# A change to a kernel

A Trainium2 kernel in raw Bass. Each change is traced through the code before it is run; then its result is given, and at the end why.

## The inputs

From the reference program:

~~~python
D_MODEL = 2048
BATCH = 1
SEQ = 256
DEPTH = 1
CHUNK = 64
EPS = 1e-6
GLA_HEADS = 4
GLA_WIDTH = D_MODEL // 2
GLA_DV = GLA_WIDTH // GLA_HEADS
GLA_DK = GLA_DV // 2
GLA_QK = GLA_HEADS * GLA_DK
GLA_GATE_RANK = 16
GLA_TAU = 16.0
MLSTM_HEADS = 4
MLSTM_WIDTH = D_MODEL - GLA_WIDTH
MLSTM_DV = MLSTM_WIDTH // MLSTM_HEADS
MLSTM_DK = MLSTM_DV // 2
MLSTM_QK = MLSTM_HEADS * MLSTM_DK
CONV_WIDTH = 4
IN_SPLITS = (GLA_QK, GLA_QK, GLA_WIDTH, GLA_WIDTH, GLA_GATE_RANK,
             MLSTM_QK, MLSTM_QK, MLSTM_WIDTH, MLSTM_WIDTH, MLSTM_HEADS, MLSTM_HEADS)
IN_COLS = sum(IN_SPLITS)
PEER_HEADS = 8
N_KEYS = 128
N_EXPERTS = N_KEYS * N_KEYS
PEER_QDIM = 256
PEER_TOPK = 16
PEER_BLOCK = 128
PLE_DIM = 256
kernel_name = "hybrid_gla_mlstm_peer_ple"
_drawn_inputs = setup_inputs
def setup_inputs(seed: int = 0) -> dict:
    key = jax.random.key(seed)
    ks = jax.random.split(key, 24)
    f32 = jnp.float32
    def nrm(k, shape, scale):
        return jax.random.normal(k, shape, f32) * scale
    def gain(k, shape):
        return 1.0 + 0.02 * jax.random.normal(k, shape, f32)
    return {
        "x": nrm(ks[0], (BATCH, SEQ, D_MODEL), 1.0),
        "p": nrm(ks[1], (DEPTH, BATCH, SEQ, PLE_DIM), 1.0),
        "norm_mix": gain(ks[2], (DEPTH, D_MODEL)),
        "w_in": nrm(ks[3], (DEPTH, D_MODEL, IN_COLS), D_MODEL ** -0.5),
        "gla_gate_up": nrm(ks[4], (DEPTH, GLA_GATE_RANK, GLA_QK), GLA_GATE_RANK ** -0.5),
        "gla_gate_bias": nrm(ks[5], (DEPTH, GLA_QK), 0.1),
        "gla_norm": gain(ks[6], (DEPTH, GLA_WIDTH)),
        "mlstm_conv_w": nrm(ks[7], (DEPTH, CONV_WIDTH, 2 * MLSTM_QK), CONV_WIDTH ** -0.5),
        "mlstm_conv_b": nrm(ks[8], (DEPTH, 2 * MLSTM_QK), 0.02),
        "mlstm_igate_bias": nrm(ks[9], (DEPTH, MLSTM_HEADS), 0.1),
        "mlstm_fgate_bias": 3.0 + 3.0 * jax.random.uniform(ks[10], (DEPTH, MLSTM_HEADS), f32),
        "mlstm_norm": gain(ks[11], (DEPTH, MLSTM_WIDTH)),
        "w_out": nrm(ks[12], (DEPTH, GLA_WIDTH + MLSTM_WIDTH, D_MODEL), (GLA_WIDTH + MLSTM_WIDTH) ** -0.5),
        "norm_ffn": gain(ks[13], (DEPTH, D_MODEL)),
        "peer_query": nrm(ks[14], (DEPTH, D_MODEL, PEER_HEADS * PEER_QDIM), D_MODEL ** -0.5),
        "peer_sub_keys": nrm(ks[15], (DEPTH, PEER_HEADS, 2, N_KEYS, PEER_QDIM // 2), (PEER_QDIM // 2) ** -0.5),
        "peer_u": nrm(ks[16], (DEPTH, N_EXPERTS, D_MODEL), D_MODEL ** -0.5),
        "peer_v": nrm(ks[17], (DEPTH, N_EXPERTS, D_MODEL), 0.5),
        "norm_ple": gain(ks[18], (DEPTH, D_MODEL)),
        "w_ple": nrm(ks[19], (DEPTH, PLE_DIM, D_MODEL), PLE_DIM ** -0.5),
        "w_ple_gate": nrm(ks[20], (DEPTH, D_MODEL, D_MODEL), D_MODEL ** -0.5),
        "norm_final": gain(ks[21], (D_MODEL,)),
    }
def setup_inputs(seed=0):
    import zlib
    import numpy as np
    out = dict(_drawn_inputs(seed))
    spreads = {}
    factors = {'gla_norm': 24.06,
     'mlstm_conv_b': 3.103,
     'mlstm_igate_bias': 64.0,
     'mlstm_norm': 26.463,
     'norm_ple': 200.0,
     'norm_final': 21.194,
     'norm_ffn': 9.271}
    for name, (base, spread) in spreads.items():
        noise = np.random.default_rng([zlib.crc32(name.encode()), seed]).standard_normal(out[name].shape)
        drawn = base * np.exp(spread * noise) if base else spread * noise
        out[name] = __import__('jax').numpy.asarray(drawn.astype(out[name].dtype))
    for name, factor in factors.items():
        out[name] = (out[name] * factor).astype(out[name].dtype)
    return out
~~~

## The kernel

This version passes the check below. Parts that the changes do not touch are left out, as marked.

~~~python
from contextlib import ExitStack
import concourse.bass as bass
from concourse import mybir
F32 = mybir.dt.float32
F32R = mybir.dt.float32r
BF16 = mybir.dt.bfloat16
I32 = mybir.dt.int32
U32 = mybir.dt.uint32
U8 = mybir.dt.uint8
ALU = mybir.AluOpType
ACT = mybir.ActivationFunctionType
AXX = mybir.AxisListType.X
P = 128
def build(nc, x, p, norm_mix, w_in, gate_up, gate_bias, gla_norm, conv_w, conv_b, ig_bias, fg_bias,
          mlstm_norm, w_out, norm_ffn, peer_query, sub_keys, peer_u, peer_v, norm_ple, w_ple,
          w_ple_gate, norm_final, out):
    _, S, D = x.shape
    NB = S // P
    KT = D // P
    CW = 512
    NQ = 4
    KQ = KT // NQ
# ... lines 23 to 31 left out
    PH, NK = sub_keys.shape[1], sub_keys.shape[3]
    TOPK = 16
    G = NB * PH
    PLE = p.shape[3]
    LEVELS = P.bit_length() - 1
    DEEP = 4
# ... lines 38 to 43 left out
    NA = (GLR + GATES - C2) // CW
    ND = D // CW
    gB, gG = NA, NA + ND
    def slices(w):
        v = w.rearrange("(q k p) n -> q p k n", k=KQ, p=P)
        return [v[q] for q in range(NQ)]
    ctx = ExitStack()
    with ctx:
        KB = 1024
        def at(name, shape, dt, off):
            return nc.alloc_sbuf_tensor_at(name, shape, dt, offset=off)
        base, top = 16512, 229344
        used = [base]
        def next_to(name, shape, dt):
# ... lines 58 to 61 left out
            t = at(name, shape, dt, used[0])
# ... lines 63 to 67 left out
        w_hi_gate = at("w_hi_gate", [P, 2, KQ, CW], F32R, base + 16 * KB)
        w_lo_gate = at("w_lo_gate", [P, 2, KQ, CW], F32R, base + 32 * KB)
        sc = at("sc", [P, G, 2 * NK], F32, base + 16 * KB)
        raw = next_to("raw", [P, NQ, KQ, CW], F32)
        off_w = used[0]
        w_hi = next_to("w_hi", [P, 2, KQ, CW], F32R)
        w_lo = next_to("w_lo", [P, 2, KQ, CW], F32R)
        v_ring = at("v_ring", [P, DEEP, D], F32, off_w)
        t_hi_gate = at("t_hi_gate", [P, KT, S], F32R, off_w)
        t_lo_gate = at("t_lo_gate", [P, KT, S], F32R, off_w + 16 * KB)
        conv = at("conv", [P, 2 * H, S], F32, used[0])
# ... lines 79 to 85 left out
        diag = next_to("diag", [P, DEEP, P], F32)
        stat = next_to("stat", [P, 64], F32)
        nwt = next_to("nwt", [P, 8], F32)
        scope = used[0]
# ... lines 90 to 94 left out
        mo = at("mo", [P, NB, W2], F32, off_q)
# ... lines 96 to 104 left out
        stx2 = at("stx2", [P, H, P], F32, used[0])
# ... lines 106 to 113 left out
        stack = at("stack", [NPAR, P], F32, off_q)
        wsm = at("wsm", [P, KT, NSM], F32, off_q + 16 * KB)
        wsm_hl = at("wsm_hl", [P, KT, 2 * NSM], F32R, off_q + 18 * KB)
        it_i = at("it_i", [P, P], I32, off_q + 22 * KB)
        it_p = at("it_p", [P, P], I32, off_q + 22 * KB + 512)
        it_x = at("it_x", [P, P], I32, off_q + 23 * KB)
        it_s = at("it_s", [P, P], I32, off_q + 23 * KB + 512)
        it_u = at("it_u", [P, P], F32, off_q + 22 * KB)
        used[0] = scope
        xn2 = next_to("xn2", [P, NB, D], F32)
        off_tq = used[0]
        t_q = next_to("t_q", [P, KT, S], F32)
# ... lines 126 to 132 stand in the diff
        hn = u_ring[:, 2:4, :]
        off_qt = used[0]
        qt = next_to("qt", [P, 4, S], F32)
        pin = at("pin", [P, NB, PLE], F32, off_qt)
        pt = at("pt", [P, PLE // P, S], F32, off_qt + 2 * KB)
        ple23 = at("ple23", [P, 2, NB, CW], F32, used[0])
        keyst = next_to("keyst", [P, 2 * PH, P], F32)
        s2 = next_to("s2", [P, 2, NK], F32)
        wk = next_to("wk", [P, 2, NK], F32)
# ... lines 142 to 168 left out
        def sem(name):
            return ctx.enter_context(nc.semaphore(name))
        x_in = [sem(f"x_in{b}") for b in range(NB)]
        par_in, wsm_in, gup_in, gb_in = sem("par_in"), sem("wsm_in"), sem("gup_in"), sem("gb_in")
        keys_in, nffn_in, nfin_in, p_in, wple_in = (sem(n) for n in ("keys_in", "nffn_in", "nfin_in", "p_in", "wple_in"))
        raw_in = [sem(f"raw_in{q}") for q in range(NQ)]
        hi_done, lo_done, slice_used = sem("hi_done"), sem("lo_done"), sem("slice_used")
        acc_free = [sem(f"acc_free{i}") for i in range(2)]
        mix_ready = sem("mix_ready")
        mix_free = [sem(f"mix_free{i}") for i in range(2)]
        const_ready, mask_ready = sem("const_ready"), sem("mask_ready")
        tf_ready, thi_done, tlo_done = sem("tf_ready"), sem("thi_done"), sem("tlo_done")
        ssq_ready, var_ready, sqrt_ready = sem("ssq_ready"), sem("var_ready"), sem("sqrt_ready")
        src_ready = sem("src_ready")
        smw_hi, smw_lo, sm_ready, smt_ready = sem("smw_hi"), sem("smw_lo"), sem("sm_ready"), sem("smt_ready")
        abs_ready, softp = sem("abs_ready"), sem("softp")
        diff_ready, decay_ready, qk_ready = sem("diff_ready"), sem("decay_ready"), sem("qk_ready")
        st_ready = sem("st_ready")
        hsq_ready, hvar_ready, hsqrt_ready = sem("hsq_ready"), sem("hvar_ready"), sem("hsqrt_ready")
        tap0_ready, conv_ready, silu_ready, rows_ready = (
            sem(n) for n in ("tap0_ready", "conv_ready", "silu_ready", "rows_ready"))
        out_copied = sem("out_copied")
# ... lines 191 to 197 stand in the diff
        xn2_ready, h_ready, h_chunk = sem("xn2_ready"), sem("h_ready"), sem("h_chunk")
        idx_ready, idx_taken, idx_moved = sem("idx_ready"), sem("idx_taken"), sem("idx_moved")
        u_in = [sem(f"u_in{i}") for i in range(DEEP)]
        v_in = [sem(f"v_in{i}") for i in range(DEEP)]
        v_free_dve = sem("v_free_dve")
        u_free, v_free = sem("u_free"), sem("v_free")
        top_ready, gelu_ready, w_ready, diag_ready = sem("top_ready"), sem("gelu_ready"), sem("w_ready"), sem("diag_ready")
        exp_ready = sem("exp_ready")
        peer_ready, peer_taken = sem("peer_ready"), sem("peer_taken")
        pt_ready, ple_ready, gate_ready, gate_last = sem("pt_ready"), sem("ple_ready"), sem("gate_ready"), sem("gate_last")
        out_ready = [sem(f"out_ready{b}") for b in range(NB)]
        out_done = sem("out_done")
# ... lines 210 to 214 left out
        names += ["pt"] + [f"pl{c}" for c in range(ND)] + [f"tG{i}" for i in range(4)]
# ... lines 216 to 224 left out
        def take_mix(pe, name):
# ... lines 226 to 228 left out
            elif m >= 2:
# ... lines 230 to 238 left out
        def staged(phase, i):
            return t_q[:, 4 * i:4 * i + 4, :] if phase == "Q" else tfp[:, i % 2, :, :]
        dve_picks = range(DEEP - 1, TOPK, DEEP)
        pe_picks = [k for k in range(TOPK) if k not in dve_picks]
        def free_before(k):
            return DEEP + (G - 1) * TOPK + pe_picks.index(k - DEEP) + 1
        L0 = 11
        PH_NO = {"A": 0, "B": 1, "G": 2}
        EARLY = 6
        def tokens_of(phase):
# ... lines 249 to 254 stand in the diff
            return acc[1][:, (hh % 2) * CW:(hh % 2 + 1) * CW]
        def qt_of(hh):
            return qt[:, 2 * (hh % 2):2 * (hh % 2) + 2, :]
        with nc.Block() as block:
            @block.sync
            def _(sp):
                for b in range(NB):
                    sp.dma_start(h[:, b, :], x[0, b * P:(b + 1) * P, :]).then_inc(x_in[b], 16)
                sp.wait_ge(par_in, 16 * 8)
                sp.wait_ge(wsm_in, 32)
                def stream(w, g0, n, col0):
                    quarter = slices(w)
                    def chunk(g, col):
                        for q in range(NQ):
                            if not (isinstance(g, int) and g == 0):
                                sp.wait_ge(lo_done, g * NQ + q - NQ + 1)
                            sp.dma_start(raw[:, q, :, :], quarter[q][:, :, col]).then_inc(raw_in[q], 16)
                    first = 1 if g0 == 0 else 0
                    if first:
                        chunk(0, slice(col0, col0 + CW))
                    with sp.Fori(first, n) as c:
                        chunk(c + g0, bass.ds(c * CW + col0, CW))
                stream(w_in[0], 0, 2, 0)
                stream(w_in[0], 2, 2, C2)
                stream(w_in[0], 4, 2, 2 * GQK)
# ... lines 280 to 304 stand in the diff
                stream(w_ple_gate[0], gG + 1, ND - 1, CW)
                for b in range(NB):
                    sp.wait_ge(out_ready[b], 1)
                    sp.dma_start(out[0, b * P:(b + 1) * P, :], hn[:, b, :]).then_inc(out_done, 16)
                sp.wait_ge(out_done, 16 * NB)
            @block.gpsimd
            def _(pool):
                nc.gpsimd.memset(ident[:, :], 0.0)
                pool.drain()
                nc.gpsimd.affine_select(out=ident[:, :], in_=ident[:, :], compare_op=ALU.not_equal, fill=1.0,
                                        base=0, pattern=[[-1, P]], channel_multiplier=1)
                nc.gpsimd.iota(it_i[:, :], pattern=[[1, P]], base=0, channel_multiplier=0)
                nc.gpsimd.iota(it_p[:, :], pattern=[[0, P]], base=0, channel_multiplier=1)
# ... lines 318 to 323 left out
                nc.gpsimd.affine_select(out=cbias[:, :], in_=cbias[:, :], compare_op=ALU.is_ge, fill=BIG,
                                        base=0, pattern=[[1, P]], channel_multiplier=-1)
                nc.gpsimd.affine_select(out=sel[:, :, :], in_=sel[:, :, :], compare_op=ALU.not_equal, fill=1.0,
                                        base=0, pattern=[[-1, H], [0, P]], channel_multiplier=1)
                pool.drain().then_inc(const_ready, 1)
                pool.wait_ge(tlo_done, 8)
                pool.dma_start(keys[:, :, :], sub_keys[0].rearrange("h t k d -> k (h t) d")).then_inc(keys_in, 16)
                pool.dma_start(nrow[:, :], norm_ffn[0].partition_broadcast(P)).then_inc(nffn_in, 16)
                nc.gpsimd.iota(ti[:, 0, :], pattern=[[1, TOPK]], base=0, channel_multiplier=0)
# ... lines 333 to 338 left out
                def step(g, e, up, down, lead=0, last=False):
                    if down:
                        pool.wait_ge(idx_taken, g)
                        tock(0)
                        nc.gpsimd.tensor_copy(idxv[:, e, :], idxu[:, 1 - e, :]).then_inc(idx_moved, 1)
                    if up:
                        pool.wait_ge(idx_ready, g + 1)
                        tock(1)
                        nc.gpsimd.tensor_copy(idxu[:, e, :], idxn[:, :]).then_inc(idx_taken, 1)
                        pool.wait_ge(idx_taken, g + 1)
                        tock(2)
# ... lines 350 to 360 stand in the diff
                                u_ring[:, k % DEEP, :], None, u_rows,
                                bass.IndirectOffsetOnAxis(idxu[:, e, k:k + 1], 0)).then_inc(u_in[k % DEEP], 16)
                        if down and i >= lead:
                            k = i - lead
                            if not last or k < DEEP:
                                pool.wait_ge(v_free, (g - 1) * TOPK + k + 1)
                            elif k in dve_picks:
                                pool.wait_ge(v_free_dve, k // DEEP)
                            else:
                                pool.wait_ge(v_free, free_before(k))
                            nc.gpsimd.tensor_tensor(tick[:, 2 * k + 1:2 * k + 2], tick[:, 2 * TOPK + 4:2 * TOPK + 5], tick[:, 2 * TOPK + 5:2 * TOPK + 6], ALU.add)
                            nc.gpsimd.indirect_dma_start(
                                v_ring[:, k % DEEP, :], None, v_rows,
                                bass.IndirectOffsetOnAxis(idxv[:, e, k:k + 1], 0)).then_inc(v_in[k % DEEP], 16)
# ... lines 375 to 386 left out
            def _(act):
                def rms_square(src, junk, phase_no, b):
                    act.activation(junk, src, ACT.Square, accum_out=stat[:, 2 * phase_no + b:2 * phase_no + b + 1]).then_inc(ssq_ready, 1)
                def rms_sqrt(n, lo, hi):
                    act.wait_ge(var_ready, n)
                    act.activation(stat[:, 16 + lo:16 + hi], stat[:, 8 + lo:8 + hi], ACT.Sqrt).then_inc(sqrt_ready, 1)
                def t_hi_part(phase, items=range(4)):
                    no = PH_NO[phase]
                    for i in items:
                        act.wait_ge(tf_ready, 4 * no + i + 1)
# ... lines 397 to 403 stand in the diff
                def copy_out(g, dst, func, scale=1.0):
                    act.wait_ge(slice_used, NQ * (g + 1))
                    act.activation(dst, acc_view(g), func, scale=scale).then_inc(acc_free[g % 2], 1)
                def acc_view(g):
                    if g < 4:
                        return acc[g % 2][:, :].rearrange("p (s t) -> p s t", t=S)
                    return acc[g % 2][:, :].rearrange("p (b n) -> p b n", n=CW)
                def rows(dst0, vec, n):
                    act.dma_start(stack[dst0:dst0 + n, :], vec).then_inc(par_in, 16)
# ... lines 413 to 426 left out
                for b in range(NB):
                    act.wait_ge(x_in[b], 16)
                    rms_square(h[:, b, :], y[:, b, :], 0, b)
# ... lines 430 to 514 left out
                        if g * NQ + q >= 2:
                            split_hi(g * NQ + q)
                        if q == 1 and g >= 1:
                            put_out(g - 1)
                        act_slot(g * NQ + q)
                split_hi(NQ * gB)
                put_out(NA - 1)
                split_hi(NQ * gB + 1)
                t_hi_part("B", (2, 3))
                for s in range(NQ * gB + 2, NQ * gG):
                    split_hi(s)
                act.wait_ge(h_ready, NB)
                for b in range(NB):
                    rms_square(h[:, b, :], xn2[:, b, :], 1, b)
                rms_sqrt(3, 2, 4)
                def take_query(hh):
                    act.wait_ge(q_ready, hh + 1)
                    if hh >= 2:
                        act.wait_ge(score_ready, hh - 1)
                    act.activation(qt_of(hh), q_bank(hh).rearrange("p (a t) -> p a t", t=S), ACT.Copy).then_inc(qt_ready, 1)
                def softmax_top(g):
                    act.wait_ge(top_ready, g + 1)
                    act.activation(ex[:, :], topc[:, :], ACT.Exp, bias=esm[:, 0:1], accum_out=esm[:, 1:2]).then_inc(exp_ready, 1)
                def gelu_of(g):
                    act.wait_ge(u_free, DEEP + TOPK * (g + 1))
                    act.activation(act_a[:, :], dots[:, :], ACT.Gelu_apprx_tanh).then_inc(gelu_ready, 1)
                def diags(g, picks=range(TOPK)):
                    if picks[0] == 0:
                        act.wait_ge(w_ready, g + 1)
                    for k in picks:
                        act.wait_ge(v_free, g * TOPK + k + 1)
                        act.activation(diag[:, k % DEEP, :], ident[:, :], ACT.Copy, scale=wgt[:, k:k + 1]).then_inc(diag_ready, 1)
# ... lines 547 to 551 left out
                for hh in range(1, EARLY):
                    take_query(hh)
                gelu_of(0)
                for g in range(1, 1 + PH - EARLY):
# ... lines 556 to 559 left out
                with act.Fori(1 + PH - EARLY, G - 1) as g:
# ... lines 561 to 565 left out
                for c in range(ND - 1):
                    diags(G - 2, range(4 * c + 4, 4 * c + 8))
                    if c < ND - 2:
                        take_ple(c)
                gelu_of(G - 1)
                take_ple(ND - 2)
                take_ple(ND - 1)
                act.drain().then_inc(ple_ready, ND)
                act.wait_ge(w_ready, G)
                for k in pe_picks:
                    act.wait_ge(v_free, (G - 1) * TOPK + k + 1 if k < DEEP else free_before(k))
                    act.activation(diag[:, k % DEEP, :], ident[:, :], ACT.Copy, scale=wgt[:, k:k + 1]).then_inc(diag_ready, 1)
                split_hi(NQ * gG)
                split_hi(NQ * gG + 1)
# ... lines 580 to 583 left out
                def gate(c):
                    if c >= 2:
                        act.wait_ge(h_ready, 2 * NB + c - 1)
                    act.wait_ge(slice_used, NQ * (gG + c + 1))
                    for b in range(NB):
                        ins = act.activation(gt[:, c % 2, b, :], acc_view(gG + c)[:, b, :], ACT.Sigmoid, scale=stat[:, 20 + b:21 + b])
                    ins.then_inc(acc_free[(gG + c) % 2], 1)
                    act.drain().then_inc(gate_ready, 1)
                for g in range(gG, gG + ND):
                    for q in range(NQ):
                        if g * NQ + q >= NQ * gG + 2:
                            split_hi(g * NQ + q)
                        if (g, q) == (gG, 2):
                            act.wait_ge(h_ready, 2 * NB)
                            for b in range(NB):
                                rms_square(h[:, b, :], junk_g[b], 2, b)
                        if (g, q) == (gG, 3):
                            rms_sqrt(4, 4, 6)
                        if q == 1 and g == gG + 1:
                            act.wait_ge(rs_ready, 1)
                        if q == 1 and g > gG:
                            gate(g - gG - 1)
                act.wait_ge(h_ready, 2 * NB + ND - 1)
                for b in range(NB):
                    act.activation(junk_g[b][:, 0:3 * CW], h[:, b, 0:3 * CW], ACT.Square, accum_out=stat[:, 24 + b:25 + b]).then_inc(ssq_ready, 1)
                act.wait_ge(slice_used, NQ * (gG + ND))
                for b in range(NB):
                    act.activation(gt[:, (ND - 1) % 2, b, :], acc_view(gG + ND - 1)[:, b, :], ACT.Sigmoid,
                                   scale=stat[:, 20 + b:21 + b]).then_inc(gate_last, 1)
                for b in range(NB):
                    act.wait_ge(h_ready, 2 * NB + ND + b)
# ... lines 615 to 619 left out
            def _(dve):
# ... lines 621 to 638 left out
                def t_scale(phase, gain, i):
# ... lines 640 to 645 left out
                    w_done = tq_ready if phase == "Q" else tf_ready
# ... lines 647 to 649 left out
                def t_lo_part(phase, i):
                    dve.wait_ge(thi_done, 4 * PH_NO[phase] + i + 1)
                    hi, lo = tokens_of(phase)
                    V.tensor_tensor(part(lo, phase, i), staged(phase, i), part(hi, phase, i).bitcast(F32),
                                    ALU.subtract).then_inc(tlo_done, 1)
                def split_lo(s):
                    q = s % NQ
                    dve.wait_ge(hi_done, s + 1)
                    if s >= 2:
                        dve.wait_ge(slice_used, s - 1)
                    hi, lo = weights_of(s)
                    V.tensor_tensor(lo[:, s % 2, :, :], raw[:, q, :, :], hi[:, s % 2, :, :].bitcast(F32),
                                    ALU.subtract).then_inc(lo_done, 1)
                dve.wait_ge(const_ready, 1)
                dve.drain().then_inc(u_free, DEEP)
                dve.drain().then_inc(v_free, DEEP)
# ... lines 666 to 880 left out
                split_lo(NQ * gB)
# ... lines 882 to 884 left out
                split_lo(NQ * gB + 1)
# ... lines 886 to 889 left out
                def add_chunk(c):
                    g = gB + c
                    dve.wait_ge(slice_used, NQ * (g + 1))
# ... lines 893 to 898 left out
                for g in range(gB, gG):
                    for q in range(NQ):
                        c = g - gB
                        if g * NQ + q >= NQ * gB + 2:
# ... lines 903 to 909 left out
                        if (c, q) == (2, 2):
                            take_keys(1)
                            dve.drain().then_inc(keyst_ready, 1)
                        if (c, q) == (ND - 1, 3):
                            t_scale("Q", pF, 2)
                add_chunk(ND - 1)
                dve.drain().then_inc(h_ready, NB)
                t_scale("Q", pF, 3)
                def take_scores(hh):
                    dve.wait_ge(score_ready, hh + 1)
                    for b in range(NB):
                        ins = V.tensor_scalar(sc[:, b * PH + hh, :], score_bank(hh)[:, b * 2 * NK:(b + 1) * 2 * NK],
# ... lines 922 to 924 left out
                def top_k_stage(g, n):
# ... lines 926 to 969 left out
                    if n == 11:
                        if not (isinstance(g, int) and g == 0):
# ... lines 972 to 980 left out
                def products(g, b, picks=range(TOPK), select=None):
                    for k in picks:
                        dve.wait_ge(u_in[k % DEEP], 16 * (TOPK // DEEP) * g + 16 * (k // DEEP + 1))
                        V.tensor_tensor_reduce(out=u_ring[:, k % DEEP, :], in0=u_ring[:, k % DEEP, :], in1=xn2[:, b, :],
# ... lines 985 to 994 left out
                dve.wait_ge(const_ready, 2)
                def normed(b):
                    V.scalar_tensor_tensor(xn2[:, b, :], h[:, b, :], stat[:, 18 + b:19 + b], nrow[:, :],
                                           ALU.mult, ALU.mult).then_inc(xn2_ready, 1)
                rms_scale(3, 4, 2, 4)
                dve.wait_ge(nffn_in, 16)
                normed(0)
                take_scores(0)
                dve.drain()
# ... lines 1004 to 1010 stand in the diff
                    products(0, 0, (k,))
                    top_k_stage(1, 2 * (k - 5))
                    top_k_stage(1, 2 * (k - 5) + 1)
                products(0, 0, range(11, 13))
                take_scores(2)
                products(0, 0, range(13, 15))
                take_scores(3)
                products(0, 0, range(15, TOPK))
                weights(0)
# ... lines 1020 to 1022 left out
                    V.tensor_tensor(hv, hv, pairs[i][:, :], ALU.add)
                    dve.drain().then_inc(src_ready, 1)
                def one_group(g, b, more=()):
                    dve.drain()
                    current_top(g)
                    products(g, b, select=g + 1)
                    for hh in more:
                        take_scores(hh)
                    weights(g)
                one_group(1, 0, (4, 5))
# ... lines 1033 to 1038 stand in the diff
                current_top(G - 2)
                add_half(0, mix, 0)
                add_half(0, mix, 1)
                dve.drain().then_inc(h_ready, 1)
                dve.drain().then_inc(peer_taken, 1)
                products(G - 2, NB - 1, select=G - 1)
                weights(G - 2)
                dve.drain()
                current_top(G - 1)
                wait_mix(dve, "pt")
# ... lines 1049 to 1052 left out
                def add_row(k):
                    dve.wait_ge(v_in[k % DEEP], 16 * (TOPK // DEEP) * (G - 1) + 16 * (k // DEEP + 1))
                    V.scalar_tensor_tensor(h[:, 1, :], v_ring[:, k % DEEP, :], wgt[:, k:k + 1], h[:, 1, :],
# ... lines 1056 to 1058 left out
                for k in dve_picks:
# ... lines 1060 to 1062 left out
                    if k == dve_picks[-1]:
                        split_lo(NQ * gG)
                        split_lo(NQ * gG + 1)
# ... lines 1066 to 1090 left out
                for g in range(gG, gG + ND):
                    for q in range(NQ):
                        if g * NQ + q >= NQ * gG + 2:
                            split_lo(g * NQ + q)
                        if (g, q) == (gG, 3):
                            rms_scale(4, 6, 4, 6)
                            dve.drain().then_inc(rs_ready, 1)
                        if q == 2 and g > gG:
                            add_ple(g - gG - 1)
                            gain_of(g - gG - 1)
                cols = slice((ND - 1) * CW, D)
                for b in range(NB):
                    dve.wait_ge(gate_last, b + 1)
                    gb = gt[:, (ND - 1) % 2, b, :]
                    V.tensor_tensor(gb, gb, ple_tile(ND - 1)[:, b, :], ALU.mult)
                    dve.drain()
                    V.tensor_tensor(h[:, b, cols], h[:, b, cols], gb, ALU.add).then_inc(h_ready, 1)
                gain_of(ND - 1)
# ... lines 1109 to 1115 left out
            def _(pe):
                T = nc.tensor
                def transposes(phase, items=range(4)):
                    src = src_blocks(phase)
                    for i in items:
# ... lines 1121 to 1124 left out
                        for k in range(8):
                            kt = kh * 8 + k
                            o = mix_of(name)[:, k * P:(k + 1) * P]
                            if phase == "A":
                                ins = T.matmul(o, src[:, b, kt * P:(kt + 1) * P], diag[:, b, :], start=True, stop=True)
                            else:
                                ins = T.transpose(o, src[:, b, kt * P:(kt + 1) * P], ident[:, :])
# ... lines 1132 to 1135 left out
                def token_slice(set_no, s_slot, q, lo_count, blocks=range(NB)):
                    t_hi, t_lo = tokens_of("G" if lo_count > NQ * gG else "B")
                    w_hi, w_lo = weights_of(lo_count - 1)
                    pe.wait_ge(lo_done, lo_count)
                    for k in range(KQ):
                        kt = q * KQ + k
                        for b in blocks:
                            tok = slice(b * P, (b + 1) * P)
                            for n, (a, w) in enumerate(((t_hi, w_hi), (t_hi, w_lo), (t_lo, w_hi))):
                                ins = T.matmul(acc[set_no][:, b * CW:(b + 1) * CW], a[:, kt, tok], w[:, s_slot, k, :],
                                               start=(kt == 0 and n == 0), stop=(kt == KT - 1 and n == 2))
                    if blocks[-1] == NB - 1:
                        ins.then_inc(slice_used, 1)
                def column_slice(set_no, s_slot, q, lo_count):
                    pe.wait_ge(lo_done, lo_count)
                    for k in range(KQ):
                        kt = q * KQ + k
                        for c in range(CW // P):
                            for n, (w, a) in enumerate(((w_hi, t_hi), (w_hi, t_lo), (w_lo, t_hi))):
                                ins = T.matmul(acc[set_no][:, c * S:(c + 1) * S], w[:, s_slot, k, c * P:(c + 1) * P], a[:, kt, :],
                                               start=(kt == 0 and n == 0 and c % 2 == 0), stop=(kt == KT - 1 and n == 2),
                                               skip_group_check=True)
                    ins.then_inc(slice_used, 1)
# ... lines 1159 to 1166 left out
                T.transpose(mix_of("par")[:, 0:NPAR], stack[:, :], ident[0:NPAR, 0:NPAR]).then_inc(mix_ready, 1)
                transposes("A")
                pe.wait_ge(tlo_done, 2)
                def small_products():
# ... lines 1171 to 1173 left out
                    for kt in range(KT):
                        T.matmul(m[0:2 * NSM, 0:S], wsm_hl[:, kt, :], t_hi[:, kt, :], start=(kt == 0), stop=False, skip_group_check=True)
                        ins = T.matmul(m[0:NSM, 0:S], wsm_hl[:, kt, 0:NSM], t_lo[:, kt, :], start=False, stop=(kt == KT - 1), skip_group_check=True)
                    ins.then_inc(mix_ready, 1)
                def level_item(name, lv):
# ... lines 1179 to 1186 left out
                    if lv == LEVELS and name != "lvd":
                        for n in range(H):
                            ins = T.matmul(m[:, n * P:(n + 1) * P], kk[:, n, 0:P], qq[:, n, P:2 * P], start=True, stop=True)
                    else:
                        for b in range(NB):
                            for n in range(H):
                                ins = T.matmul(m[:, (b * H + n) * P:(b * H + n + 1) * P], kk[:, n, b * P:(b + 1) * P],
                                               qq[:, n, b * P:(b + 1) * P], start=True, stop=True)
                    ins.then_inc(mix_ready, 1)
                def attend(name, within, across, values):
                    b = int(name[-1])
                    take_mix(pe, name)
                    for n in range(H):
                        o, cols = mix_of(name)[:, n * DV:(n + 1) * DV], slice(n * DV, (n + 1) * DV)
                        ins = T.matmul(o, within[:, b, n, :], values[:, b, cols], start=True, stop=(b == 0))
                        if b == 1:
                            ins = T.matmul(o, across[:, n, :], values[:, 0, cols], start=False, stop=True)
                    ins.then_inc(mix_ready, 1)
                def pe_slot(s):
                    if s == 1:
                        pe.wait_ge(tlo_done, 4)
                        small_products()
                    if s == 3:
# ... lines 1210 to 1212 left out
                        T.matmul(m[0:RANK, 0:S], sm_sum[:, 0:RANK], small_t, start=True, stop=True)
                        T.matmul(m[0:H, S:2 * S], sm_sum[:, RANK:RANK + H], small_t, start=True, stop=True)
                        T.matmul(m[0:H, 2 * S:3 * S], sm_sum[:, RANK + H:NSM], small_t, start=True, stop=True).then_inc(mix_ready, 1)
                    if s == 5:
# ... lines 1217 to 1219 left out
                        for n in range(H):
                            ins = T.matmul(mix_of("z")[:, n * S:(n + 1) * S], gup[:, n * DK:(n + 1) * DK], glr[:, :], start=True, stop=True)
# ... lines 1222 to 1224 left out
                    if s == L0 + 1:
                        take_mix(pe, "cols")
                        pe.wait_ge(rows_ready, 1)
                        for i, row in enumerate((0, 4)):
                            for b in range(NB):
                                c = i * 8 + b * H
                                ins = T.transpose(mix_of("cols")[:, c:c + H], rowm[0:H, row, b * P:(b + 1) * P], ident[0:H, 0:H])
                        ins.then_inc(mix_ready, 1)
                        take_mix(pe, "mbc")
                        for n in range(H):
                            ins = T.matmul(mix_of("mbc")[:, n * S:(n + 1) * S], sel[:, n, :], rowm[0:H, 3, :], start=True, stop=True)
# ... lines 1236 to 1244 left out
                    if s == 33:
                        take_mix(pe, "ps")
                        pe.wait_ge(silu_ready, 1)
                        for b in range(NB):
                            for n in range(H):
                                ins = T.matmul(mix_of("ps")[:, (b * H + n) * P:(b * H + n + 1) * P], conv[:, H + n, b * P:(b + 1) * P],
# ... lines 1251 to 1253 left out
                        for n in range(H):
                            ins = T.matmul(mix_of("psx")[:, n * P:(n + 1) * P], conv[:, H + n, 0:P], conv[:, n, P:2 * P], start=True, stop=True)
                        ins.then_inc(mix_ready, 1)
                    if s == 35:
                        pe.wait_ge(st_ready, 2)
                        take_mix(pe, "den")
                        for b in range(NB):
                            for n in range(H):
                                o = mix_of("den")[:, b * H + n:b * H + n + 1]
                                ins = T.matmul(o, st2[:, b, n, :], ones[:, :], start=True, stop=(b == 0))
                                if b == 1:
                                    ins = T.matmul(o, stx2[:, n, :], ones[:, :], start=False, stop=True)
# ... lines 1266 to 1274 left out
                pe.wait_ge(tlo_done, 6)
                def transpose_h(c):
                    pe.wait_ge(h_chunk, c + 1)
                    take_mix(pe, f"tQ{c}")
                    for k in range(4):
                        for b in range(NB):
                            ins = T.transpose(mix_of(f"tQ{c}")[:, (k * NB + b) * P:(k * NB + b + 1) * P],
                                              h[:, b, (4 * c + k) * P:(4 * c + k + 1) * P], ident[:, :])
                    ins.then_inc(mix_ready, 1)
                def after_b(s):
                    r = s - NQ * gB
                    if r == 0:
                        transposes("B", (2, 3))
                    if r == 1:
                        pe.wait_ge(tlo_done, 8)
                    if r in (5, 9, 13):
                        transpose_h(r // 4 - 1)
                    if r == 7:
                        for i in range(2):
                            take_mix(pe, f"key{i}")
                            pe.wait_ge(keys_in, 16)
                            for k in range(8):
                                ins = T.transpose(mix_of(f"key{i}")[:, k * P:(k + 1) * P], keys[:, i * 8 + k, :], ident[:, :])
                            ins.then_inc(mix_ready, 1)
                for g in range(gB, gG):
                    chunk(g, token_slice, after_b)
                def query(hh, kts):
                    c = hh // 2
                    for kt in kts:
                        q, k = kt // KQ, kt % KQ
                        if kt == 0:
                            pe.wait_ge(acc_free[0], gG // 2)
# ... lines 1307 to 1323 stand in the diff
                    if hh == 0:
                        pe.wait_ge(acc_free[1], gG // 2)
                    if hh >= 2:
                        pe.wait_ge(score_taken, hh - 1)
                    for b in range(NB):
                        for a in range(2):
                            ins = T.matmul(score_bank(hh)[:, (b * 2 + a) * P:(b * 2 + a + 1) * P], qt_of(hh)[:, a, b * P:(b + 1) * P],
                                           keyst[:, hh * 2 + a, :], start=True, stop=True)
                    ins.then_inc(score_ready, 1)
                query(0, range(0, KQ))
                transpose_h(ND - 1)
                query(0, range(KQ, KT))
                scores(0)
                for hh in range(1, EARLY):
                    query(hh, range(0, KQ))
                    if hh > 1:
                        scores(hh - 1)
                    query(hh, range(KQ, KT))
                scores(EARLY - 1)
                for b, pairs in enumerate((mix, acc)):
                    if b == 1:
                        pe.wait_ge(score_taken, PH)
# ... lines 1346 to 1349 left out
                    for i in range(2):
                        for j in range(2):
                            T.matmul(pairs[i][:, j * CW:(j + 1) * CW], zero16[:, 0:P], zero16[:, :], start=True, stop=False, skip_group_check=True)
                    def down(g, picks, last=False, between=None):
                        for k in picks:
                            pe.wait_ge(diag_ready, g * TOPK + (pe_picks.index(k) if last else k) + 1)
                            pe.wait_ge(v_in[k % DEEP], 16 * (TOPK // DEEP) * g + 16 * (k // DEEP + 1))
                            for j in range(4):
                                ins = T.matmul(pairs[j // 2][:, (j % 2) * CW:(j % 2 + 1) * CW], diag[:, k % DEEP, :],
                                               v_ring[:, k % DEEP, j * CW:(j + 1) * CW], start=False, stop=False, skip_group_check=True)
# ... lines 1360 to 1362 left out
                    def query_between(g):
                        def between(k):
                            if g < PH - EARLY:
# ... lines 1366 to 1369 left out
                    if b == 0:
                        for g in range(PH - EARLY + 1):
                            down(g, range(TOPK), between=query_between(g))
                    with pe.Fori(b * PH + (PH - EARLY + 1) * (b == 0), (b + 1) * PH - 2 * (b == NB - 1)) as g:
                        down(g, range(TOPK))
                    if b == NB - 1:
                        take_mix(pe, "pt")
                        pe.wait_ge(p_in, 16)
                        for bb in range(NB):
                            for k in range(PLE // P):
                                ins = T.transpose(mix_of("pt")[:, k * S + bb * P:k * S + (bb + 1) * P], pin[:, bb, k * P:(k + 1) * P], ident[:, :])
                        ins.then_inc(mix_ready, 1)
                        for c in range(ND):
# ... lines 1383 to 1387 left out
                            for bb in range(NB):
                                for k in range(PLE // P):
                                    ins = T.matmul(mix_of(f"pl{c}")[:, bb * CW:(bb + 1) * CW], pt[:, k, bb * P:(bb + 1) * P],
# ... lines 1391 to 1395 left out
                    for i in range(2):
                        for j in range(2):
                            ins = T.matmul(pairs[i][:, j * CW:(j + 1) * CW], zero16[:, 0:P], zero16[:, :], start=False, stop=True, skip_group_check=True)
                    ins.then_inc(peer_ready, 1)
                for q in range(2):
                    pe.wait_ge(tlo_done, 9)
                    pe.wait_ge(src_ready, 2 * NB + 3)
                    token_slice(gG % 2, q, q, gG * NQ + q + 1, blocks=(0,))
                    transposes("G", (2 + q,))
                pe.wait_ge(tlo_done, 11)
                for q in range(2):
                    token_slice(gG % 2, q, q, gG * NQ + q + 1, blocks=(1,))
                pe.wait_ge(tlo_done, 12)
                for q in range(2, NQ):
                    token_slice(gG % 2, q % 2, q, gG * NQ + q + 1)
                pe.wait_ge(peer_taken, 2)
                for c in range(1, ND):
                    g = gG + c
# ... lines 1414 to 1417 left out
_INS = ['x', 'p', 'norm_mix', 'w_in', 'gla_gate_up', 'gla_gate_bias', 'gla_norm', 'mlstm_conv_w', 'mlstm_conv_b',
        'mlstm_igate_bias', 'mlstm_fgate_bias', 'mlstm_norm', 'w_out', 'norm_ffn', 'peer_query', 'peer_sub_keys',
# ... lines 1420 to 1436 left out
~~~

## The check

Each version is built for the chip and then run in the instruction-level simulator with its race detector on. The run must end, and the outputs must be finite and agree with the reference within bounds. A version can fail by a data race, a semaphore race, a deadlock, NaN or inf, wrong values, a read of memory that it has not written, or a refusal by the build. The simulator fills memory that was never written with NaN and refuses most reads of bytes that still belong to an earlier tile.

## Change 1, to the kernel above

~~~diff
--- before.py
+++ after.py
@@ -126,7 +126,11 @@
         wple = at("wple", [P, PLE // P, D], F32, off_tq)
         off_u = used[0]
         u_ring = next_to("u_ring", [P, DEEP, D], F32)
-        keys = at("keys", [P, 2 * PH, P], F32, off_u)
+        keys = at("keys", [P, 2 * PH, P], F32, scope)
+        qw_u = at("qw_u", [P, NQ, KQ, CW], F32, off_u)
+        qw_v = at("qw_v", [P, NQ, KQ, CW], F32, off_w)
+        qw_t = at("qw_t", [P, 2, KQ, CW], F32, base + 32 * KB)
+        qw_x = at("qw_x", [P, KQ, CW], F32, scope + 8 * KB)
         gt = at("gt", [P, 2, NB, CW], F32, off_u)
         ple01 = at("ple01", [P, 2, NB, CW], F32, scope)
         junk_g = [xn2[:, 1, :], u_ring[:, 1, :]]
@@ -191,7 +195,10 @@
         expo_ready, wexp_ready = sem("expo_ready"), sem("wexp_ready")
         denr_ready = sem("denr_ready")
         keyst_ready = sem("keyst_ready")
-        tq_ready, q_used = sem("tq_ready"), sem("q_used")
+        tq_ready = sem("tq_ready")
+        q_in = [sem(f"q_in{c}") for c in range(ND)]
+        q_rest = sem("q_rest")
+        u_slot_read = sem("u_slot_read")
         q_ready, qt_ready = sem("q_ready"), sem("qt_ready")
         score_ready, score_taken = sem("score_ready"), sem("score_taken")
         rs_ready = sem("rs_ready")
@@ -249,6 +256,10 @@
             return (t_hi_gate, t_lo_gate) if phase == "G" else (t_hi, t_lo)
         def weights_of(s):
             return (w_hi_gate, w_lo_gate) if s >= NQ * gG else (w_hi, w_lo)
+        def query_slice(c, q):
+            if c == ND - 1:
+                return (qw_t[:, 0], qw_t[:, 1], qw_x[:, :, :], raw[:, 0])[q]
+            return (qw_u, qw_v, raw)[c][:, q, :, :]
         def q_bank(hh):
             return acc[0][:, (hh % 2) * CW:(hh % 2 + 1) * CW]
         def score_bank(hh):
@@ -280,25 +291,30 @@
                 stream(w_in[0], 6, 2, C2 + 2 * GQK)
                 stream(w_in[0], 8, 2, 2 * GQK + W2)
                 stream(w_in[0], 10, 2, C2 + 2 * GQK + W2)
-                stream(w_out[0], gB, ND, 0)
-                def query_slice_used(c, q):
-                    if q == NQ - 1:
-                        sp.wait_ge(q_ready, 2 * c + 2)
-                    else:
-                        sp.wait_ge(q_used, c * (NQ - 1) + q + 1)
-                quarter = slices(peer_query[0])
-                for c in range(ND):
-                    for q in range(NQ):
-                        if c == 0:
-                            sp.wait_ge(lo_done, (gG - 1) * NQ + q + 1)
-                        else:
-                            query_slice_used(c - 1, q)
-                        sp.dma_start(raw[:, q, :, :], quarter[q][:, :, c * CW:(c + 1) * CW]).then_inc(raw_in[q], 16)
+                quarters = slices(peer_query[0])
+                def query_load(c, q, done):
+                    sp.dma_start(query_slice(c, q), quarters[q][:, :, c * CW:(c + 1) * CW]).then_inc(done, 16)
+                stream(w_out[0], gB, 2, 0)
+                sp.wait_ge(tlo_done, 8)
+                for q in range(NQ):
+                    query_load(0, q, q_in[0])
+                stream(w_out[0], gB + 2, 2, 2 * CW)
+                for q in range(NQ):
+                    sp.wait_ge(lo_done, (gG - 1) * NQ + q + 1)
+                    query_load(2, q, q_in[2])
+                sp.wait_ge(slice_used, NQ * gG)
+                for q in range(NQ):
+                    query_load(1, q, q_in[1])
+                sp.wait_ge(keyst_ready, 1)
+                for q in range(NQ - 1):
+                    query_load(3, q, q_in[3])
+                sp.wait_ge(q_ready, 6)
+                query_load(3, NQ - 1, q_rest)
                 quarter = slices(w_ple_gate[0])
                 for q in range(NQ):
                     if q == NQ // 2:
                         sp.wait_ge(v_in[DEEP - 1], 16 * (TOPK // DEEP) * G)
-                    query_slice_used(ND - 1, q)
+                    sp.wait_ge(q_ready, PH)
                     sp.dma_start(raw[:, q, :, :], quarter[q][:, :, 0:CW]).then_inc(raw_in[q], 16)
                 sp.wait_ge(xn2_ready, NB)
                 sp.dma_start(nrow[:, :], norm_final.partition_broadcast(P)).then_inc(nfin_in, 16)
@@ -350,11 +366,18 @@
                     if down:
                         pool.wait_ge(idx_moved, g)
                         tock(3)
+                        if isinstance(g, int) and g == 1:
+                            pool.wait_ge(q_ready, 4)
                     if lead:
                         pool.dma_start(wple[:, :, :], w_ple[0].rearrange("(k p) n -> p k n", p=P)).then_inc(wple_in, 16)
                     for i in range(TOPK + lead):
                         if up and i < TOPK:
                             k = i
+                            if isinstance(g, int) and g == 0 and k < DEEP:
+                                if k == DEEP - 1:
+                                    pool.wait_ge(q_ready, 2)
+                                else:
+                                    pool.wait_ge(u_slot_read, k + 1)
                             pool.wait_ge(u_free, g * TOPK + k + 1)
                             nc.gpsimd.tensor_tensor(tick[:, 2 * k:2 * k + 1], tick[:, 2 * TOPK + 4:2 * TOPK + 5], tick[:, 2 * TOPK + 5:2 * TOPK + 6], ALU.add)
                             nc.gpsimd.indirect_dma_start(
@@ -397,7 +420,7 @@
                         act.activation(part(tokens_of(phase)[0], phase, i), staged(phase, i), ACT.Copy).then_inc(thi_done, 1)
                 def split_hi(s):
                     g, q = s // NQ, s % NQ
-                    act.wait_ge(raw_in[q], 16 * (g + 1 + (ND if g >= gG else 0)))
+                    act.wait_ge(raw_in[q], 16 * (g + 1))
                     if s >= 2:
                         act.wait_ge(slice_used, s - 1)
                     act.activation(weights_of(s)[0][:, s % 2, :, :], raw[:, q, :, :], ACT.Copy).then_inc(hi_done, 1)
@@ -1004,7 +1027,6 @@
                 top_k(0)
                 dve.drain()
                 current_top(0)
-                normed(1)
                 products(0, 0, range(0, 5))
                 take_scores(1)
                 for k in range(5, 11):
@@ -1033,6 +1055,10 @@
                 for hh in range(EARLY, PH):
                     one_group(hh - EARLY + 2, 0, (hh,))
                 for b in range(NB):
+                    if b == NB - 1:
+                        dve.wait_ge(score_ready, PH)
+                        normed(NB - 1)
+                        dve.drain()
                     with dve.Fori(max(b * PH, PH - EARLY + 2), (b + 1) * PH - 2 * (b == NB - 1)) as g:
                         one_group(g, b)
                 dve.drain()
@@ -1307,17 +1333,20 @@
                             if hh >= 2:
                                 pe.wait_ge(qt_ready, hh - 1)
                         if k == 0:
-                            pe.wait_ge(raw_in[q], 16 * (gG + c + 1))
+                            if kt == 0:
+                                pe.wait_ge(q_in[c], 16 * (NQ - (c == ND - 1)))
+                            if c == ND - 1 and q == NQ - 1:
+                                pe.wait_ge(q_rest, 16)
                             if hh == 0:
                                 pe.wait_ge(tq_ready, q + 1)
                         for a in range(2):
                             n0 = (hh % 2) * 2 * P + a * P
-                            ins = T.matmul(q_bank(hh)[:, a * S:(a + 1) * S], raw[:, q, k, n0:n0 + P], t_q[:, kt, :],
+                            ins = T.matmul(q_bank(hh)[:, a * S:(a + 1) * S], query_slice(c, q)[:, k, n0:n0 + P], t_q[:, kt, :],
                                            start=(kt == 0 and a == 0), stop=(kt == KT - 1), skip_group_check=True)
                         if kt == KT - 1:
                             ins.then_inc(q_ready, 1)
-                        elif k == KQ - 1 and hh % 2 == 1:
-                            ins.then_inc(q_used, 1)
+                        elif k == KQ - 1 and hh == 1:
+                            ins.then_inc(u_slot_read, 1)
                 def scores(hh):
                     pe.wait_ge(keyst_ready, 1)
                     pe.wait_ge(qt_ready, hh + 1)
~~~

### Trace

1. The hunks in order.
 - Allocations: `keys` moves from `off_u` to `scope`. New are `qw_u` (32 KiB at `off_u`), `qw_v` (32 KiB at `off_w`), `qw_t` (16 KiB at `base + 32 * KB`) and `qw_x` (8 KiB at `scope + 8 * KB`).
 - Semaphores: `q_used` goes; `q_in[0..3]`, `q_rest` and `u_slot_read` come.
 - `query_slice(c, q)` maps c=0 to `qw_u`, 1 to `qw_v`, 2 to `raw`, 3 to the two halves of `qw_t`, `qw_x` and `raw[:, 0]`.
 - Sync queue: `w_out` is streamed in two halves, with the query loads placed between and after them.
 - Pool: group 0 waits `u_slot_read` or `q_ready` 2; group 1 with `down` waits `q_ready` 4.
 - `split_hi`: the `raw_in` count loses its `ND` term.
 - Vector: `normed(1)` moves behind `score_ready` `PH`.
 - PE: `query` reads `query_slice` and waits `q_in`/`q_rest`.

2. Counts of `raw_in`. Each chunk g in 0..15 adds 16 to every quarter (gB=12, gG=16: six `w_in` streams of 2, then 2+2 of `w_out`). Query loads no longer touch it. The first gate load makes 16*17, which is `16 * (g + 1)` at g=16. The second `w_out` half uses g = c+14 and columns from 2*CW, so chunks 2 and 3 are covered once each. This balances.

3. Load c=0 into `qw_u`, after `tlo_done` 8. The low parts of A and B are complete, so phase-B sources have been transposed. Which mixer scratch lay over those 32 KiB stands in left-out lines; the old `keys` used the first 8 KiB under the same count. The rest is not decided here. The wait cannot block the B work: both splits of gB and the phase-B transposes need only chunks already issued.

4. Load c=2 into `raw[:, q]` waits `lo_done` (15*4+q+1). The split of that slice has been read by ACT (`hi_done` precedes the Vector split) and by Vector. Load c=1 into `qw_v` covers `w_hi` and `w_lo`, and waits `slice_used` 64. Those increments sit on the last matmul of each slice, and the Trainium skill on TensorE says matmuls complete in program order, so no matmul still reads the weights.

5. Load c=3, quarters 0 and 1, into `qw_t`. At `base + 32 * KB` the printed `w_lo_gate` also starts; it is written only for s >= 64, whose `raw` load waits `q_ready` 8. `sc` spans base+16 to base+32 KiB (16*256*4 = 16 KiB), so it does not meet `qw_t`. Other tenants there are in left-out lines.

6. Load c=3, quarter 2, into `qw_x`. `xn2` is the first allocation after `used[0] = scope`, of shape [P, 2, 2048] in F32: 16 KiB. `xn2[:, 0, :]` is scope..scope+8 KiB and `xn2[:, 1, :]` is scope+8..scope+16 KiB. `qw_x` is 4*512*4 = 8192 bytes from scope+8 KiB, so it is exactly `xn2[:, 1, :]`. Who writes `xn2[:, 1, :]` before query 7 has ended? `normed(1)` was moved behind `dve.wait_ge(score_ready, PH)`, which follows query(7) on the PE; that writer is closed.

7. A second writer remains on ACT: `rms_square(h[:, b, :], xn2[:, b, :], 1, b)` for b in 0, 1. `act.activation(junk, src, ACT.Square, ...)` writes all 2048 elements of `xn2[:, 1, :]` as junk. The diff does not alter it. Its wait is `act.wait_ge(h_ready, NB)`, which Vector increments after `add_chunk(ND - 1)`, which waits `slice_used` 64.

8. Is the DMA ordered against that write? Sync passes `slice_used` 64, issues the c=1 loads, passes `keyst_ready` 1 and issues `qw_x`. `keyst_ready` is incremented at (c, q) == (2, 2), before the last `add_chunk`, so it carries nothing from `h_ready` or the square. Sync waits neither `ssq_ready` nor `h_ready`. In the other direction ACT does not wait `q_in[3]` before the square. Both accesses become free after `slice_used` 64, with no edge either way. If the DMA lands first, the squares of `h` replace the peer query weights of quarter 2; if it lands later the values are right, but the pair is still unordered.

9. Does the `xn2[:, 0, :]` half have the same trouble with `keys`? PE transposes read `keys` at r=7, `take_keys(1)` waits for that and comes before `h_ready` on Vector, so the junk write of b=0 follows the reads. That half is ordered.

10. Pool waits. For group 0, `u_slot_read` reaches 3 in query(1) (q = 0, 1, 2), and q=3 is covered by `q_ready` 2. PE reads all of hh=0 before hh=1, so each `qw_u` quarter is finished when its slot is gathered. Vector's `products(0, 0, range(0, 5))` before `take_scores(1)` is not a cycle: query(1) needs no score to be taken.

11. Group 1 `down` waits `q_ready` 4. query(3) needs `qt_ready` 2 and comes after scores(2), which needs `score_taken` 1 from `take_scores(0)`. None of these needs the group-1 gathers. `qw_v` is then fully read before `v_ring` is written.

12. PE waits. `q_in[c]` is awaited at its full 64, or 48 for c=3, so no partial count of several DMAs is trusted; `q_rest` 16 covers `raw[:, 0]`, loaded after `q_ready` 6, when hh 4 and 5 have read it. The gate loads wait `q_ready` 8. No cycle shows.

13. `normed(1)` late: `nrow` is reloaded only after `xn2_ready` `NB`, and `h[:, 1, :]` has not been added to by then. The `dve.drain()` behind it stands before the b=1 products. This is sound.

14. Weighing. The certain fault is step 8: an ACT write and a DMA write of the same 8 KiB with no ordering on any schedule, so the detector should report it whatever the timing. Wrong values are only a consequence on some timings, and unseen overlays are not needed for the finding. A data race is forecast.

Verdict before the run: it fails with a data race (chance of passing: 5 in 100).

### Result

The version failed with a data race.

~~~text
RaceCondition: Single-core race (core 0)
WRITE(qw_x_108) without proper synchronization with prior op WRITE(xn2_100) which is Activation instruction #156, but this WRITE is only synchronized with Activation instructions through #154. The current op is SDMA packets on HWDGE queue of SP (qSPDynamicHW) engines 0,1,2,3,4,5,6,7,8,9,10,11,12,13,14,15 (#80 on engine 0).
Prior Instruction I-2071 : ACT Activation out=[dt.float32@xn2_100_set+2048:[[4096, 128], [1, 2048]], dt.float32@stat_69_set+3:[[64, 128], [1, 1]]] in=[dt.float32@h_49_set+2048:[[4096, 128], [1, 2048]], 0, 1, 0] func=ActivationFunctionType.Square  update:S[ssq_ready]++1
Current Instruction I-485 :  SP DMACopy out=[dt.float32@qw_x_108_set:[[2048, 128], [512, 4], [1, 512]]] in=[dt.float32@in_peer_query_dram_set+2098688:[[2048, 128], [262144, 4], [1, 512]]] queue=qSPDynamicHW mode=Copy oob_is_err=True cce_op=AluOpType.bypass single_packet=False ant_dge_precooked=True  update:S[q_in3]+=16
~~~

## Trying a fix

Step 8 found it: the prior write is ACT's `Square` into `xn2_100` at element 2048, increasing `ssq_ready`; the current one is SP's `qw_x_108` load, updating `q_in3`. SP must await `ssq_ready` 4: two phase-0 and two phase-1 squares.

~~~diff
--- before.py
+++ after.py
@@ -307,4 +307,5 @@
                     query_load(1, q, q_in[1])
                 sp.wait_ge(keyst_ready, 1)
+                sp.wait_ge(ssq_ready, 2 * NB)
                 for q in range(NQ - 1):
                     query_load(3, q, q_in[3])
~~~

The fourth `ssq_ready` increment belongs to the square of `xn2[:, 1, :]`, so the load follows that write; later increments follow on ACT, so the count is not raced. The square needs only `h_ready` 2 and the `w_out` chunks, none of which need query slice 3, so no cycle appears. The count agrees with the 4 in `rms_scale(3, 4, 2, 4)`. What remains is an overlay in left-out lines that the first race hid. Chance of passing: 84 in 100.

The patched version passed the check.

The pass confirms that waiting for `ssq_ready` 4 orders the `qw_x` load behind the Square; the patched version was not run on a chip. It cures the fault but adds more order than needed: the wait stands before the loop, so quarters 0 and 1 into `qw_t` also lose their possible overlap with the Squares. Reading the 4 in `rms_scale(3, 4, 2, 4)` as a count guesses at a left-out body. That the fourth increment is that Square's also assumes that the left-out ACT lines increment `ssq_ready` no further before it; the pass bears this out.

## Why change 1 failed

The deciding rule comes from the Trainium skill's overview: engines run in parallel and synchronize only through semaphores. Before the change, query slices went to `raw`, so `xn2[:, 1, :]` had no such tenant and the Square's junk output met no load. A chip would be exposed too: if the load landed first, squares would replace query weights (not run).

The trace in hindsight. The forecast was right. Step 8 decided it, resting on step 6's overlay and step 7's unchanged Square.

One loose claim, without effect on the verdict: step 11, "query(3) needs `qt_ready` 2 and comes after scores(2)". The code runs `query(hh, range(0, KQ))` first, then `scores(hh - 1)`, then the other three quarters, so only the rest of query(3), with its `q_ready` increment, comes after scores(2).

Step 9 rests on the left-out body of `take_keys`; steps 3 and 5 leave unseen overlays open. The patched version's pass settles these for the checker only.

To carry over. When a DMA's destination is overlaid on an existing buffer, list every read and write of those bytes, including unchanged activations that use the buffer only for junk output, and find for each one what orders it before or after the load, such as semaphore waits, direct or through other engines, or an explicit drain.
